# A change to a kernel

A Trainium2 kernel in Tile for eight cores. Each change is traced through the code before it is run; then its result is given, and at the end why.

## The inputs

From the reference program:

~~~python
D_MODEL = 1024
BATCH = 1
SEQ = 1024
DEPTH = 1
MIX_WIDTH = D_MODEL
HGRN_WIDTH = MIX_WIDTH // 2
HGRN_HEADS = 4
HGRN_HEAD_DIM = HGRN_WIDTH // HGRN_HEADS
CONV_WIDTH = MIX_WIDTH - HGRN_WIDTH
CONV_GROUPS = 8
CONV_K = 3
FFN_CONV_K = 3
D_FF = 2816
CHUNK = 64
EPS = 1e-6
IN_COLS = 4 * HGRN_WIDTH + 3 * CONV_WIDTH
kernel_name = "hgrn2_shortconv_parallel_hybrid"
_drawn_inputs = setup_float32
def setup_float32(seed: int = 0) -> dict:
    key = jax.random.key(0)
    ks = jax.random.split(key, 14)
    f32 = jnp.float32
    def gain(k, shape):
        return 1.0 + 0.05 * jax.random.normal(k, shape, f32)
    return {
        "x": jax.random.normal(ks[0], (BATCH, SEQ, D_MODEL), f32),
        "lb_param": jax.random.normal(ks[1], (DEPTH, HGRN_WIDTH), f32),
        "w_in": jax.random.normal(ks[2], (DEPTH, D_MODEL, IN_COLS), f32) * D_MODEL ** -0.5,
        "w_out": jax.random.normal(ks[3], (DEPTH, MIX_WIDTH, D_MODEL), f32) * MIX_WIDTH ** -0.5,
        "conv_w": jax.random.normal(ks[4], (DEPTH, CONV_K, CONV_WIDTH), f32) * CONV_K ** -0.5,
        "ffn_w_up": jax.random.normal(ks[5], (DEPTH, D_MODEL, 2 * D_FF), f32) * D_MODEL ** -0.5,
        "ffn_conv_w": jax.random.normal(ks[6], (DEPTH, FFN_CONV_K, 2 * D_FF), f32) * FFN_CONV_K ** -0.5,
        "ffn_w_down": jax.random.normal(ks[7], (DEPTH, D_FF, D_MODEL), f32) * D_FF ** -0.5,
        "hgrn_norm_g": gain(ks[8], (DEPTH, HGRN_WIDTH)),
        "pre_mix_g": gain(ks[9], (DEPTH, D_MODEL)),
        "post_mix_g": gain(ks[10], (DEPTH, D_MODEL)),
        "pre_ffn_g": gain(ks[11], (DEPTH, D_MODEL)),
        "post_ffn_g": gain(ks[12], (DEPTH, D_MODEL)),
    }
def setup_float32(seed=0):
    import zlib
    import numpy as np
    out = dict(_drawn_inputs(seed))
    spreads = {}
    factors = {'hgrn_norm_g': 2.737}
    for name, (base, spread) in spreads.items():
        noise = np.random.default_rng([zlib.crc32(name.encode()), seed]).standard_normal(out[name].shape)
        drawn = base * np.exp(spread * noise) if base else spread * noise
        out[name] = __import__('jax').numpy.asarray(drawn.astype(out[name].dtype))
    for name, factor in factors.items():
        out[name] = (out[name] * factor).astype(out[name].dtype)
    return out
def setup_inputs():
    return {k: jnp.asarray(v).astype(jnp.bfloat16) for k, v in setup_float32(0).items()}
~~~

## The kernel

This version passes the check below. Parts that the changes do not touch are left out, as marked.

~~~python
import ml_dtypes
import numpy as np
import concourse.bass as bass
from concourse import mybir
from concourse.libnrt import PhysicalAddress, get_dma_mask_from_physical, logical_to_physical_core_id
BF = mybir.dt.bfloat16
F32 = mybir.dt.float32
I32 = mybir.dt.int32
AF = mybir.ActivationFunctionType
OP = mybir.AluOpType
ENG = mybir.EngineType
EPS = 1e-6
GROUPS = [list(range(8))]
SENT = 16 * 3 + 32 + 4 + 16 + 64 + 32 + 24
LEVELS = (0, 1, 2, 4, 8, 16)
def input_shard_spec():
    return {}
def p2p(tc, cc, moves, waits=None, done=None):
    for arm in tc.SwitchCoreId([ENG.Pool], n=128):
        me, base, node = arm.logical % 8, arm.logical - arm.logical % 8, int(arm) // 128
        legs = []
        for d, dst, src, sem, n in moves(me):
            phys = logical_to_physical_core_id(base + d, node, trn_type="TRN2")
            legs.append((get_dma_mask_from_physical(arm.pa.phys, phys), phys, dst, src, sem, n))
        taken, transfers = 0, []
        for reach, phys, dst, src, sem, n in sorted(legs, key=lambda leg: bin(leg[0]).count("1")):
            free = [i for i in range(16) if (reach & ~taken) >> i & 1][:n]
            assert len(free) == n
            mask = sum(1 << i for i in free)
            taken |= mask
            to = bass.Dst(dst, rid=arm.pa.rid, pnc=PhysicalAddress.from_phys(phys).pnc, write_sem=sem.sem)
            transfers.append(bass.RemoteDMATransfer(
                dma_engine_mask=mask, srcs=[src], dsts=[to], alu_op=bass.HOSTGEN_ALU_COPY))
        if transfers:
            cc.remote_dma_fused(transfers, local_sem=done)
        for sem, inc, acquired in (waits(me) if waits else ()):
            cc.wait_inc(sem, inc, acquire=acquired, block_collective=not acquired)
def level_masks():
    s = np.arange(128)[:, None] % 32
    t = np.arange(32)[None, :]
    out = [(s == t)]
    for m in LEVELS[1:]:
        out.append((s // (2 * m) == t // (2 * m)) & (s // m % 2 == 0) & (t // m % 2 == 1))
    return np.stack(out, 1).astype(ml_dtypes.bfloat16)
def kernel(tc, ins, outs):
    nc = tc.nc
    V, S, T, G = nc.vector, nc.scalar, nc.tensor, nc.gpsimd
    x, w_in, w_out = ins["x"][0], ins["w_in"][0], ins["w_out"][0]
    w_up, w_dn = ins["ffn_w_up"][0], ins["ffn_w_down"][0]
    pid = nc.partition_id()
    q, e = pid // 2, pid % 2
    ident_d = nc.inline_tensor(np.eye(128, dtype=ml_dtypes.bfloat16), name="c_ident")
    lmask_d = nc.inline_tensor(level_masks(), name="c_lmask")
    flags = np.zeros((8, 128, 14), np.float32)
    for r in range(8):
        for j in range(3):
            flags[r, :, 2 * j:2 * j + 2] = j < r // 2
# ... lines 58 to 61 left out
    with tc.sbuf_pool(name="sb", bufs=1) as sb, tc.sbuf_pool(name="wk", bufs=2) as wk, \
            tc.sbuf_pool(name="uw", bufs=3) as uw, \
            tc.psum_pool(name="ps", bufs=7) as pp, tc.psum_pool(name="pw", bufs=1) as pw, \
            tc.manual_schedule(engines={ENG.PE, ENG.Activation, ENG.DVE, ENG.Pool, ENG.SP}):
        def psum(shape, dt=F32):
            return pp.tile(shape, dt, name="bank", tag="bank")
        bulk, depth = [], 4
        def load(out, in_, pieces=2):
            n = out.shape[1]
            pieces = min(n, pieces)
            cuts = [n * i // pieces for i in range(pieces + 1)]
            for a, b in zip(cuts, cuts[1:]):
                i = nc.sync.dma_start(out=out[:, a:b], in_=in_[:, a:b])
                if len(bulk) >= depth:
                    after(i, bulk[-depth])
                bulk.append(i)
        def after(late, early):
            tc.add_manual_dep(late.ins, early.ins.name, mybir.DependencyInfo(
                mybir.DependencyClass.Sync, mybir.DependencyReason.DATA), reason="bound the loads in flight")
        eps = sb.tile([128, 1], F32, name="eps")
        V.memset(eps[:], EPS)
        probe = sb.tile([128, 1], F32, name="probe")
        S.activation(out=probe[:], in_=eps[:], func=AF.Sqrt)
        xt = sb.tile([128, 2, 1024], BF, name="xt", tag="xt")
        xh = sb.tile([128, 1024], BF, name="xh", tag="xh")
        for t in range(2):
            nc.sync.dma_start(out=xt[:, t, :], in_=x[bass.ds(q * 256 + 128 * t, 128), :])
        ident = sb.tile([128, 128], BF, name="ident")
        S.dma_start(out=ident[:], in_=ident_d[:, :])
        S.dma_start(out=xh[0:2, :], in_=x[bass.ds((q * 256 + 1022) % 1024, 2), :])
        vrow1 = sb.tile([8, 128], BF, name="vrow1")
        S.dma_start(out=vrow1[:], in_=ins["pre_mix_g"][0].rearrange("(k p) -> k p", p=128))
        def load_cols(name, col):
            t = sb.tile([128, 8, 256], BF, name=name, tag=name)
            load(t[:], w_in[:, bass.ds(e * 256 + col, 256)].rearrange("(k p) c -> p k c", p=128))
            return t
        wf = load_cols("wf", 512)
        wq = load_cols("wq", 0)
        flag = sb.tile([128, 14], F32, name="flag")
        G.dma_start(out=flag[:], in_=flag_d[bass.ds(pid, 1), :, :].rearrange("a p f -> p (a f)"))
        vrow = sb.tile([82, 128], BF, name="vrow")
        G.dma_start(out=vrow[0:8, :], in_=ins["pre_ffn_g"][0].rearrange("(k p) -> k p", p=128))
        G.dma_start(out=vrow[8:10, :], in_=ins["hgrn_norm_g"][0, bass.ds(e * 256, 256)].rearrange("(k p) -> k p", p=128))
        wi = load_cols("wi", 1024)
        for t in range(3):
            G.dma_start(out=vrow[10 + 2 * t:12 + 2 * t, :],
                              in_=ins["conv_w"][0, t, bass.ds(e * 256, 256)].rearrange("(k p) -> k p", p=128))
        lmask = sb.tile([128, 6, 32], BF, name="lmask")
        G.dma_start(out=lmask[:], in_=lmask_d[:, :, :])
        wg = load_cols("wg", 1536)
        for t in range(3):
            for half in range(2):
                r0 = 16 + 33 * half + 11 * t
                G.dma_start(out=vrow[r0:r0 + 11, :],
                                  in_=ins["ffn_conv_w"][0, t, bass.ds(e * 1408 + 2816 * half, 1408)].rearrange("(k p) -> k p", p=128))
        xo = sb.tile([128, 2, 1024], BF, name="xo", tag="xt")
        wgc = load_cols("wgc", 2560)
        wch = load_cols("wch", 3072)
        wgb = load_cols("wgb", 2048)
        depth = 2
        wo = sb.tile([128, 8, 1024], BF, name="wo")
        for i, row in enumerate((512 + e * 256, e * 256, 768 - e * 256, 256 - e * 256)):
            load(wo[:, 2 * i:2 * i + 2, :], w_out[bass.ds(row, 256), :].rearrange("(k p) c -> p k c", p=128))
        nc.sync.dma_start(out=xo[:, 0, :], in_=x[bass.ds(pid * 128, 128), :])
        gpm = sb.tile([128, 1024], BF, name="gpm")
        load(gpm[:], ins["post_mix_g"][0:1, :].to_broadcast([128, 1024]), 1)
        depth = 3
        up = []
        for a, b in ((0, 2), (2, 4), (4, 6), (6, 8), (8, 11)):
            pair = []
            for half in range(2):
                t = sb.tile([128, 8, (b - a) * 128], BF, name=f"wu{a}_{half}")
                load(t[:], w_up[:, bass.ds(e * 1408 + 2816 * half + a * 128, (b - a) * 128)].rearrange("(k p) c -> p k c", p=128))
                pair.append(t)
            up += [(pair, i - a) for i in range(a, b)]
        wd = []
        for i, old in enumerate(("wf", "wq", "wi", "wg", "wgc", "wch")):
            t = sb.tile([128, 4, 512], BF, name=f"wd{i}", tag=old)
            a = 4 * i
            for lo, hi, base in ((0, 11, e * 1408), (11, 22, (1 - e) * 1408 - 1408)):
                j0, j1 = max(a, lo), min(a + 4, hi)
                if j0 < j1:
                    load(t[:, j0 - a:j1 - a, :], w_dn[bass.ds(base + j0 * 128, (j1 - j0) * 128), bass.ds(e * 512, 512)]
                         .rearrange("(k p) c -> p k c", p=128))
            wd.append(t)
        gpf = sb.tile([128, 1024], BF, name="gpf", tag="xh")
        load(gpf[:, 0:512], ins["post_ffn_g"][0:1, bass.ds(e * 512, 512)].to_broadcast([128, 512]), 1)
        st_tx = sb.tile([128, 130], F32, name="st_tx")
        st_rx = sb.tile([128, 4, 130], F32, name="st_rx")
        mxc = sb.tile([128, 2, 128], BF, name="mxc")
        mxh = sb.tile([128, 2, 128], BF, name="mxh")
        h2o = sb.tile([128, 8, 128], BF, name="h2o")
        h2p = sb.tile([128, 8, 128], BF, name="h2p")
        hl_tx = sb.tile([128, 16], BF, name="hl_tx")
        hl_rx = sb.tile([128, 2, 16], BF, name="hl_rx")
        xr = sb.tile([128, 2, 512], BF, name="xr")
        act = sb.tile([128, 11, 256], BF, name="act")
        act_rx = sb.tile([128, 11, 256], BF, name="act_rx")
        sy_tx = [sb.tile([128, 1], F32, name=f"sy_tx{t}") for t in range(2)]
        sy_rx = [sb.tile([128, 1], F32, name=f"sy_rx{t}") for t in range(2)]
        o_rx = [sb.tile([128, 4, 2, 512], BF, name="o_rx0"),
                sb.tile([128, 2, 4, 2, 256], BF, name="o_rx1")]
        zero_w = sb.tile([128, 512], BF, name="zero_w")
        V.memset(zero_w[:], 0.0)
        ones_w = sb.tile([128, 128], BF, name="ones_w")
        V.memset(ones_w[:], 1.0)
        suf = sb.tile([128, 2, 256], BF, name="suf")
        V.memset(suf[:, :, 255:256], 1.0)
        sc = sb.tile([128, 2, 2, 128], BF, name="sc")
        G.memset(sc[:], 0.0)
        wj = sb.tile([128, 3, 2], F32, name="wj")
        G.memset(wj[:, 2, :], 1.0)
        warm = pw.tile([128, 512], F32, name="warm")
        def spin(n):
            for _ in range(n):
                T.matmul(warm[:], lhsT=zero_w[:, 0:128], rhs=zero_w[:], start=True, stop=True)
        def rstd_act(ss, n, cols=1, name="ra"):
            r = wk.tile([128, cols], F32, name=f"{name}{cols}")[:]
            S.activation(out=r, in_=ss, func=AF.Sqrt, scale=1.0 / n, bias=eps[:])
            V.reciprocal(r, r)
            return r
        def rstd_parts(squares, n, name):
            parts = wk.tile([128, 3], F32, name=f"{name}p")
            squares(0, parts[:, 0:1])
            V.tensor_scalar(out=parts[:, 2:3], in0=parts[:, 0:1], scalar1=1.0 / n, scalar2=EPS, op0=OP.mult, op1=OP.add)
            squares(1, parts[:, 1:2])
            r = wk.tile([128, 1], F32, name=f"{name}r")[:]
            S.activation(out=r, in_=parts[:, 1:2], func=AF.Sqrt, scale=1.0 / n, bias=parts[:, 2:3])
            return r
        with tc.collective(replica_groups=GROUPS, sems=17, shared_outs=[
                st_rx[:], mxc[:], mxh[:], h2p[:], hl_rx[:], xr[:], act_rx[:], sy_rx[0][:], sy_rx[1][:], o_rx[0][:], o_rx[1][:]]) as cc:
            (sem_st, sem_mc, sem_mh, sem_h0, sem_h1, sem_hl, sem_x, sem_a0, sem_a1, sem_a2, sem_a3, sem_s0, sem_s1,
             sem_o0, sem_o1, sem_o2, sem_out) = cc.sems
            def send(moves):
                p2p(tc, cc, moves, done=sem_out)
            def swap(src, dst, sem):
                send(lambda r: [(r ^ 1, dst, src, sem, 16)])
                cc.wait_inc(sem, 16, acquire=[dst])
            spin(9)
            vps = psum([128, 8], BF)
            T.transpose(vps[:], vrow1[:], ident[0:8, 0:8])
            gmix = sb.tile([128, 8], F32, name="gmix")
            hT = sb.tile([128, 8, 260], BF, name="hT", tag="hT")
            junk = sb.tile([128, 1024], BF, name="junk")
            part = sb.tile([128, 2, 3], F32, name="part")
            rx = sb.tile([128, 2], F32, name="rx")
            sqx = wk.tile([128, 1024], BF, name="mg")
            dgx = [sb.tile([128, 128], BF, name=f"dgx{t}") for t in range(2)]
            def x_squares(t):
                S.activation(out=junk[:, 0:512], in_=xt[:, t, 0:512], func=AF.Square, accum_out=part[:, t, 0:1])
                V.scalar_tensor_tensor(out=sqx[:, 0:512], in0=xt[:, t, 512:1024], scalar=1.0, in1=xt[:, t, 512:1024], op0=OP.mult, op1=OP.mult, accum_out=part[:, t, 1:2])
                V.tensor_scalar(out=part[:, t, 2:3], in0=part[:, t, 1:2], scalar1=1.0 / 1024, scalar2=EPS, op0=OP.mult, op1=OP.add)
                S.activation(out=rx[:, t:t + 1], in_=part[:, t, 0:1], func=AF.Sqrt, scale=1.0 / 1024, bias=part[:, t, 2:3])
            def x_diag(t):
                V.reciprocal(rx[:, t:t + 1], rx[:, t:t + 1])
                V.tensor_scalar(out=dgx[t][:], in0=ident[:], scalar1=rx[:, t:t + 1], scalar2=None, op0=OP.mult)
            def x_transposes(t):
                tp = [psum([128, 4, 128]) for _ in range(2)]
                for k in range(8):
                    T.matmul(tp[k // 4][:, k % 4, :], lhsT=xt[:, t, 128 * k:128 * k + 128], rhs=dgx[t][:], start=True, stop=True)
                return tp
            def x_evac(eng, t, i, tp):
                c0 = 2 + 128 * t
                if eng is V:
                    V.tensor_tensor(out=hT[:, 4 * i:4 * i + 4, c0:c0 + 128], in0=tp[i][:],
                                    in1=gmix[:, 4 * i:4 * i + 4].unsqueeze(2).to_broadcast([128, 4, 128]), op=OP.mult)
                    return
                for k in range(4 * i, 4 * i + 4):
                    S.activation(out=hT[:, k, c0:c0 + 128], in_=tp[i][:, k - 4 * i, :], func=AF.Copy, scale=gmix[:, k:k + 1])
            tph = psum([128, 8, 2], BF)
            for k in range(8):
                T.transpose(tph[:, k, :], xh[0:2, 128 * k:128 * k + 128], ident[0:2, 0:2])
            sqh = sb.tile([128, 8, 2], BF, name="sqh")
            x_squares(0)
            S.activation(out=sqh[:], in_=tph[:], func=AF.Square)
            x_diag(0)
            V.tensor_copy(gmix[:], vps[:])
            spin(4)
            tp0 = x_transposes(0)
            x_squares(1)
            for k in range(4):
                S.activation(out=hT[:, k, 2:130], in_=tp0[0][:, k, :], func=AF.Copy, scale=gmix[:, k:k + 1])
            ssh = psum([128, 2])
            for k in range(8):
                T.matmul(ssh[:], lhsT=ones_w[:], rhs=sqh[:, k, :], start=k == 0, stop=k == 7)
            rh = wk.tile([128, 2], F32, name="rh")
            x_diag(1)
            x_evac(V, 0, 1, tp0)
            spin(2)
            tp1 = x_transposes(1)
            S.activation(out=rh[:], in_=ssh[:], func=AF.Sqrt, scale=1.0 / 1024, bias=eps[:])
            x_evac(V, 1, 0, tp1)
            x_evac(S, 1, 1, tp1)
            S.activation(out=probe[:], in_=eps[:], func=AF.Sigmoid)
            xg = sb.tile([128, 8, 2], F32, name="xg")
            P1f = sb.tile([128, 512], F32, name="P1")
            P = {1: P1f}
            P1 = P1f[:].rearrange("p (h s) -> p h s", h=2)
            K1 = sb.tile([128, 2, 256], BF, name="K1")
            def feat(w, h):
                ps = psum([128, 256])
                for k in range(8):
                    T.matmul(ps[:], lhsT=w[:, k, 128 * h:128 * h + 128], rhs=hT[:, k, 2:258], start=k == 0, stop=k == 7)
                return ps
            V.reciprocal(rh[:], rh[:])
            V.tensor_tensor(out=xg[:], in0=tph[:], in1=gmix[:].unsqueeze(2).to_broadcast([128, 8, 2]), op=OP.mult)
            V.tensor_tensor(out=hT[:, :, 0:2], in0=xg[:], in1=rh[:].unsqueeze(1).to_broadcast([128, 8, 2]), op=OP.mult)
            fps = [psum([128, 256]) for _ in range(2)]
            for t in range(2):
                for h in range(2):
                    for k in range(8):
                        T.matmul(fps[h][:, 128 * t:128 * t + 128], lhsT=wf[:, k, 128 * h:128 * h + 128], rhs=hT[:, k, 2 + 128 * t:130 + 128 * t], start=k == 0, stop=k == 7)
            for h in range(2):
                S.activation(out=P1[:, h, :], in_=fps[h][:], func=AF.Sigmoid)
            for h in range(2):
                S.activation(out=K1[:, h, :], in_=fps[h][:], func=AF.Sigmoid, scale=-1.0)
            Qz = sb.tile([128, 2, 256], BF, name="Qz")
            gz = sb.tile([128, 2, 256], BF, name="gz")
            vv = sb.tile([128, 2, 256], BF, name="vv")
            K256 = sb.tile([128, 2, 256], BF, name="K256")
            kt = sb.tile([128, 4, 128], BF, name="kt")
            def values(t):
                ps = psum([128, 256])
                for k in range(8):
                    T.matmul(ps[:], lhsT=hT[:, k, 2 + 128 * t:130 + 128 * t], rhs=wi[:, k, :], start=k == 0, stop=k == 7)
                S.activation(out=vv[:, t, :], in_=ps[:], func=AF.Copy, scale=float(128 ** -0.5))
            def suffix(h):
                V.tensor_tensor_scan(out=suf[:, h, 254::-1], data0=P1[:, h, 255:0:-1], data1=P1[:, h, 255:0:-1], initial=1.0, op0=OP.mult, op1=OP.bypass)
            K, Q = {1: K1[:]}, {0: Qz[:]}
            def siblings(m, side):
                pv = P[m][:].rearrange("p (n two) -> p n two", two=2)
                return pv[:, :, side].unsqueeze(2).to_broadcast([128, 256 // m, m])
            def block(ap, m, side):
                return ap.rearrange("p h s -> p (h s)").rearrange("p (n two m) -> p n two m", two=2, m=m)[:, :, side, :]
            def p_level(m):
                pv = P[m][:].rearrange("p (n two) -> p n two", two=2)
                P[2 * m] = sb.tile([128, 256 // m], F32, name=f"P{2 * m}")
                V.tensor_tensor(out=P[2 * m][:], in0=pv[:, :, 0], in1=pv[:, :, 1], op=OP.mult)
            def copy_on(eng, out, in_):
                if eng is S:
                    S.activation(out=out, in_=in_, func=AF.Copy)
                else:
                    eng.tensor_copy(out, in_)
            def k_level(m):
                new = sb.tile([128, 2, 256], BF, name=f"K{2 * m}")[:]
                G.tensor_tensor(out=block(new, m, 0), in0=block(K[m], m, 0), in1=siblings(m, 1), op=OP.mult)
                G.tensor_copy(block(new, m, 1), block(K[m], m, 1))
                K[2 * m] = new
            def q_level(m, cp=S):
                new = sb.tile([128, 2, 256], BF, name=f"Q{max(1, 2 * m)}")[:]
                if m == 0:
                    V.tensor_tensor(out=new, in0=Q[0], in1=P1, op=OP.mult)
                    Q[1] = new
                    return
                V.tensor_tensor(out=block(new, m, 1), in0=block(Q[m], m, 1), in1=siblings(m, 0), op=OP.mult)
                copy_on(cp, block(new, m, 0), block(Q[m], m, 0))
                Q[2 * m] = new
            def fine_scores(t):
                fine = psum([128, 6, 2, 32])
                for i, m in enumerate(LEVELS):
                    for h in range(2):
                        for b in range(0, 128, 32):
                            ts = slice(128 * t + b, 128 * t + b + 32)
                            T.matmul(fine[b:b + 32, i, h, :], lhsT=K[max(m, 1)][:, h, ts], rhs=Q[m][:, h, ts], start=True, stop=True)
                return fine
            def coarse_scores():
                coarse = psum([128, 2, 2, 128])
                for t in range(2):
                    for m in (32, 64):
                        for h in range(2):
                            for b in range(0, 128, 2 * m):
                                T.matmul(coarse[b:b + m, t, h, b + m:b + 2 * m], lhsT=K[m][:, h, 128 * t + b:128 * t + b + m],
                                         rhs=Q[m][:, h, 128 * t + b + m:128 * t + b + 2 * m], start=True, stop=True)
                return coarse
            def far_scores(coarse):
                for m in (32, 64):
                    for b in range(0, 128, 2 * m):
                        S.activation(out=sc[b:b + m, :, :, b + m:b + 2 * m], in_=coarse[b:b + m, :, :, b + m:b + 2 * m], func=AF.Copy)
            def near_scores(fine):
                lv = wk.tile([128, 6, 2, 2, 32], BF, name="lv", bufs=1)
                for t in range(2):
                    V.tensor_tensor(out=lv[:, :, t], in0=fine[t][:], in1=lmask[:].unsqueeze(2).to_broadcast([128, 6, 2, 32]), op=OP.mult)
                V.tensor_tensor(out=lv[:, 0:3], in0=lv[:, 0:3], in1=lv[:, 3:6], op=OP.add)
                V.tensor_tensor(out=lv[:, 0], in0=lv[:, 0], in1=lv[:, 1], op=OP.add)
                V.tensor_tensor(out=lv[:, 0], in0=lv[:, 0], in1=lv[:, 2], op=OP.add)
                for b in range(0, 128, 32):
                    copy_on(S if b % 64 else V, sc[b:b + 32, :, :, b:b + 32], lv[b:b + 32, 0])
            mixc = sb.tile([128, 2, 2, 128], BF, name="mixc")
            mixh = sb.tile([128, 2, 2, 128], BF, name="mixh")
            pr = sb.tile([128, 2, 258], BF, name="pr")
            taps = sb.tile([128, 6, 128], BF, name="taps")
            def conv_mm(w, c, lo):
                ps = psum([128, 258 - lo])
                for k in range(8):
                    T.matmul(ps[:], lhsT=w[:, k, 128 * c:128 * c + 128], rhs=hT[:, k, lo:258], start=k == 0, stop=k == 7)
                return ps
            def conv_taps(c):
                ps = psum([128, 256])
                for tap in range(3):
                    T.matmul(ps[:], lhsT=taps[:, 2 * tap + c, :], rhs=pr[:, c, tap:tap + 256], start=tap == 0, stop=tap == 2)
                return ps
            def heads(t, qs, sx):
                ot = psum([128, 2, 128])
                for h in range(2):
                    v = [vv[:, i, 128 * h:128 * h + 128] for i in range(2)]
                    terms = [(qs[:, h, :], sj[:, j, h, :]) for j in range(3)] + [(sc[:, t, h, :], v[t])]
                    if t:
                        terms.append((sx[:, h, :], v[0]))
                    for i, (a, b) in enumerate(terms):
                        T.matmul(ot[:, h, :], lhsT=a, rhs=b, start=i == 0, stop=i == len(terms) - 1)
                return ot
            def head_norm(ot):
                hs = sb.tile([128, 4], F32, name="hs")
                for t in range(2):
                    for h in range(2):
                        sq = wk.tile([128, 128], BF, name="sq")
                        S.activation(out=sq[:], in_=ot[t][:, h, :], func=AF.Square, accum_out=hs[:, 2 * t + h:2 * t + h + 1])
                r = rstd_act(hs[:], 128, cols=4)
                on = sb.tile([128, 2, 2, 128], BF, name="on")
                for h in range(2):
                    V.tensor_scalar(out=on[:, 0, h, :], in0=ot[0][:, h, :], scalar1=r[:, h:h + 1], scalar2=None, op0=OP.mult)
                    S.activation(out=on[:, 1, h, :], in_=ot[1][:, h, :], func=AF.Copy, scale=r[:, 2 + h:3 + h])
                return on
            def head_transposes(on):
                otp = psum([128, 2, 256], BF)
                for t in range(2):
                    for h in range(2):
                        T.transpose(otp[:, h, 128 * t:128 * t + 128], on[:, t, h, :], ident[:])
                return otp
            def halves(ap):
                return ap.rearrange("p (t s) -> p t s", t=2)
            def head_gate(otp):
                for h in range(2):
                    V.scalar_tensor_tensor(out=mixh[:, :, h, :], in0=halves(otp[:, h, :]), scalar=vec[:, 8 + h:9 + h],
                                           in1=halves(gz[:, h, :]), op0=OP.mult, op1=OP.mult)
            def deal(src, dst, sem):
                send(lambda r: [(r ^ 1, dst[:], src[:, 1 - r % 2], sem, 16)])
                cc.wait_inc(sem, 16, acquire=[dst[:]])
            def project(pair, lhs, w0, first=False, last=False):
                for c in range(2):
                    for k in range(2):
                        T.matmul(pair[c][:], lhsT=lhs(k), rhs=wo[:, w0 + k, 512 * c:512 * c + 512],
                                 start=first and k == 0, stop=last and k == 1)
            def own(mix):
                flat = mix[:].rearrange("p t c s -> p (t c s)")
                return lambda k: flat[:, bass.ds(e * 256 + 128 * k, 128)]
            def other(mx):
                return lambda k: mx[:, k, :]
            h2B = sb.tile([128, 8, 134], BF, name="h2B")
            xb = sb.tile([128, 1024], BF, name="xb")
            class mid_norm:
                def __init__(self, pair):
                    self.pair = pair
                def scale(self):
                    pair = self.pair
                    mg = wk.tile([128, 1024], BF, name="mg")
                    def mix_squares(c, out):
                        cs = slice(512 * c, 512 * c + 512)
                        S.activation(out=junk[:, cs], in_=pair[c][:], func=AF.Square, accum_out=out)
                        if c == 0:
                            V.tensor_tensor(out=mg[:, cs], in0=pair[c][:], in1=gpm[:, cs], op=OP.mult)
# ... lines 423 to 429 left out
                    def residual_squares(c, out):
                        cs = slice(512 * c, 512 * c + 512)
                        S.activation(out=junk[:, cs], in_=xb[:, cs], func=AF.Square, accum_out=out)
                    r2 = rstd_parts(residual_squares, 1024, "r2")
                    S.activation(out=probe[:], in_=eps[:], func=AF.Silu)
                    V.reciprocal(r2, r2)
                    dg = wk.tile([128, 128], BF, name="dg2")
                    V.tensor_scalar(out=dg[:], in0=ident[:], scalar1=r2, scalar2=None, op0=OP.mult)
                    return dg
            def mid_transposes(dg):
                groups = ((0, 4, V), (4, 7, S), (7, 8, V))
                for a, b, eng in groups:
                    tp = psum([128, b - a, 128])
                    for k in range(a, b):
                        T.matmul(tp[:, k - a, :], lhsT=xb[:, 128 * k:128 * k + 128], rhs=dg[:], start=True, stop=True)
                    if eng is V:
                        V.tensor_tensor(out=h2o[:, a:b, :], in0=tp[:], in1=vec[:, a:b].unsqueeze(2).to_broadcast([128, b - a, 128]), op=OP.mult)
                        continue
                    for k in range(a, b):
                        S.activation(out=h2o[:, k, :], in_=tp[:, k - a, :], func=AF.Copy, scale=vec[:, k:k + 1])
            pending = []
            NA, LAST = 4, 2
            def ffn_mm(i, rhs, n):
                pair, j = up[i]
                ps = []
                for half in range(2):
                    bank = psum([128, n])
                    for k in range(8):
                        T.matmul(bank[:], lhsT=pair[half][:, k, 128 * j:128 * j + 128], rhs=rhs[:, k, :], start=k == 0, stop=k == 7)
                    ps.append(bank)
                return ps
            def ffn_steps(i, rhs, n, outs_):
                m = n - 2
                cw = [[vec[:, 16 + 33 * half + 11 * tap + i:17 + 33 * half + 11 * tap + i] for tap in range(3)] for half in range(2)]
                st = {}
                def first():
                    ps = st["ps"] = ffn_mm(i, rhs, n)
                    u0 = st["u0"] = uw.tile([128, 2, 258], F32, name="u0")
                    S.activation(out=u0[:, 0, 0:m], in_=ps[0][:, 0:m], func=AF.Copy, scale=cw[0][0])
                    S.activation(out=u0[:, 1, 0:m], in_=ps[1][:, 0:m], func=AF.Copy, scale=cw[1][0])
                    V.scalar_tensor_tensor(out=u0[:, 0, 0:m], in0=ps[0][:, 1:m + 1], scalar=cw[0][1], in1=u0[:, 0, 0:m], op0=OP.mult, op1=OP.add)
                def second():
                    ps, u0 = st["ps"], st["u0"]
                    V.scalar_tensor_tensor(out=u0[:, 1, 0:m], in0=ps[1][:, 1:m + 1], scalar=cw[1][1], in1=u0[:, 1, 0:m], op0=OP.mult, op1=OP.add)
                    V.scalar_tensor_tensor(out=u0[:, 0, 0:m], in0=ps[0][:, 2:m + 2], scalar=cw[0][2], in1=u0[:, 0, 0:m], op0=OP.mult, op1=OP.add)
                def third():
                    ps, u0 = st["ps"], st["u0"]
                    uv = uw.tile([128, 258], BF, name="uv")
                    V.scalar_tensor_tensor(out=uv[:, 0:m], in0=ps[1][:, 2:m + 2], scalar=cw[1][2], in1=u0[:, 1, 0:m], op0=OP.mult, op1=OP.add)
                    pending.append((u0, uv, m, outs_))
                return [first, second, third]
            def ffn_finish():
                u0, uv, m, outs_ = pending.pop(0)
                sg = wk.tile([128, 258], BF, name="sg")
                S.activation(out=sg[:, 0:m], in_=u0[:, 0, 0:m], func=AF.Silu)
                for a, b, dst_ in outs_:
                    G.tensor_tensor(out=dst_, in0=sg[:, a:b], in1=uv[:, a:b], op=OP.mult)
            def ffn(i, rhs, n, outs_):
                for step in ffn_steps(i, rhs, n, outs_):
                    step()
                while len(pending) > 1:
                    ffn_finish()
            def tokens(i, tile, a, n):
                return act[:, i, bass.ds(tile * 128 + a, n)]
            def ffn_first(i):
                return ffn_steps(i, h2o, 128, [(0, 126, tokens(i, e, 2, 126))])
            suffix(0)
            k_level(1)
            suffix(1)
            for h in range(2):
                V.tensor_tensor(out=K256[:, h, :], in0=K1[:, h, :], in1=suf[:, h, :], op=OP.mult)
            p_level(1)
            k_level(2)
            p_level(2)
            k_level(4)
            p_level(4)
            k_level(8)
            for h in range(2):
                ps = feat(wq, h)
                S.activation(out=Qz[:, h, :], in_=ps[:], func=AF.Silu)
            ktp = psum([128, 4, 128], BF)
            for h in range(2):
                for t in range(2):
                    T.transpose(ktp[:, 2 * h + t, :], K256[:, h, 128 * t:128 * t + 128], ident[:])
            V.tensor_copy(kt[:], ktp[:])
            V.tensor_tensor(out=st_tx[:, 128:130].unsqueeze(2), in0=suf[:, :, 0:1], in1=P1[:, :, 0:1], op=OP.mult)
            q_level(0)
            q_level(1)
# ... lines 518 to 527 left out
            gps = [feat(wg, 0)]
            dst = psum([128, 2, 128])
            for h in range(2):
                for t in range(2):
                    T.matmul(dst[:, h, :], lhsT=kt[:, 2 * h + t, :], rhs=vv[:, t, 128 * h:128 * h + 128], start=t == 0, stop=t == 1)
            S.activation(out=st_tx[:, 0:128].bitcast(BF), in_=dst[:].rearrange("p a b -> p (a b)"), func=AF.Copy)
            send(lambda r: [(2 * j + r % 2, st_rx[:, r // 2, :], st_tx[:], sem_st, 4) for j in range(4)])
            cc.wait_inc(sem_st, 16, acquire=[st_rx[:]])
            k_level(64)
            gps.append(feat(wg, 1))
# ... lines 538 to 540 left out
            q_level(32, cp=V)
            vps2 = psum([128, 82], BF)
            T.transpose(vps2[:], vrow[:], ident[0:82, 0:82])
            vec = sb.tile([128, 82], F32, name="vec")
            pc = [conv_mm(wgc, 0, 0)]
            q_level(64, cp=V)
            for h in range(2):
                S.activation(out=gz[:, h, :], in_=gps[h][:], func=AF.Silu)
            S.activation(out=vec[:], in_=vps2[:], func=AF.Copy)
            S.activation(out=probe[:], in_=eps[:], func=AF.Sqrt)
            Qs = sb.tile([128, 2, 128], BF, name="Qs")
            for h in range(2):
                S.activation(out=Qs[:, h, :], in_=Q[128][:, h, 128:256], func=AF.Copy, scale=P[128][:, 2 * h:2 * h + 1])
            coarse = coarse_scores()
            sxp = psum([128, 2, 128])
            for h in range(2):
                T.matmul(sxp[:, h, :], lhsT=K[128][:, h, 0:128], rhs=Q[128][:, h, 128:256], start=True, stop=True)
            pj = sb.tile([128, 3, 2], F32, name="pj")
            sj = sb.tile([128, 3, 2, 128], BF, name="sj")
            G.tensor_tensor(out=pj[:], in0=st_rx[:, 0:3, 128:130], in1=flag[:, 0:6].rearrange("p (j h) -> p j h", h=2), op=OP.mult)
            G.tensor_tensor(out=pj[:], in0=pj[:], in1=flag[:, 6:12].rearrange("p (j h) -> p j h", h=2), op=OP.add)
            G.tensor_copy(wj[:, 1, :], pj[:, 2, :])
# ... lines 563 to 565 left out
            sx = sb.tile([128, 2, 128], BF, name="sx")
            S.activation(out=sx[:], in_=sxp[:], func=AF.Copy)
            near_scores(fine)
            for j in range(3):
                for h in range(2):
                    part = st_rx[:, j, 64 * h:64 * h + 64].bitcast(BF)
                    if h == 0:
                        V.tensor_scalar(out=sj[:, j, h, :], in0=part, scalar1=pj[:, j, h:h + 1], scalar2=None, op0=OP.mult)
                    else:
                        S.activation(out=sj[:, j, h, :], in_=part, func=AF.Copy, scale=pj[:, j, h:h + 1])
            pc.append(conv_mm(wgc, 1, 0))
            gc = sb.tile([128, 2, 258], BF, name="gc", tag="gc")
            for c in range(2):
                S.activation(out=gc[:, c, :], in_=pc[c][:], func=AF.Copy)
            ph = [conv_mm(wch, 0, 0)]
            ot = [heads(0, Q[128][:, :, 0:128], None), heads(1, Qs, sx)]
# ... lines 582 to 592 left out
            bb = sb.tile([128, 2, 258], BF, name="bb", tag="gc")
# ... lines 594 to 610 left out
            for i, sem in enumerate((sem_h0, sem_h1)):
                send(lambda r: [(r ^ 1, h2p[:, 4 * i:4 * i + 4], h2o[:, 4 * i:4 * i + 4], sem, 16)])
                cc.wait_inc(sem, 16, acquire=[h2p[:, 4 * i:4 * i + 4]])
            V.tensor_scalar(out=hl_tx[:].rearrange("p (k t) -> p k t", t=2), in0=h2o[:, :, 126:128], scalar1=flag[:, 13:14], scalar2=None, op0=OP.mult)
            send(lambda r: [((r + 1) % 8, hl_rx[:, 0], hl_tx[:], sem_hl, 2), ((r + 2) % 8, hl_rx[:, 1], hl_tx[:], sem_hl, 2)] if r % 2 else
                [(r, hl_rx[:, 1], hl_tx[:], sem_hl, 2), (r + 1, hl_rx[:, 0], hl_tx[:], sem_hl, 2)])
            cc.wait_inc(sem_hl, 4, acquire=[hl_rx[:]])
            h2 = sb.tile([128, 8, 260], BF, name="h2", tag="hT")
            G.tensor_copy(h2[:, :, 2:130], h2o[:])
# ... lines 620 to 629 left out
            send(lambda r: [(2 * (r // 2) + c, xr[:, r % 2], xb[:, 512 * c:512 * c + 512], sem_x, 8) for c in range(2)])
            cc.wait_inc(sem_x, 16, acquire=[xr[:]])
            def send_act(a, b, sem):
                swap(act[:, a:b, :], act_rx[:, a:b, :], sem)
# ... lines 634 to 649 left out
            def down(t):
                sources = [(act, 0), (act_rx, 11)]
                terms = [(src, k, w + k) for ks in (range(NA, 11), range(LAST), range(LAST, NA)) for src, w in sources for k in ks]
                early, late = terms[:LAST - NA], terms[LAST - NA:]
                ps = [psum([128, 256]) for _ in range(2)]
                steps = [(c, *term) for some in (early, late) for c in range(2) for term in some]
                if t:
                    steps.sort(key=lambda step: step[0])
                for c, src, k, w in steps:
                    T.matmul(ps[c][:], lhsT=src[:, k, 128 * t:128 * t + 128], rhs=wd[w // 4][:, w % 4, 256 * c:256 * c + 256],
                             start=w == NA, stop=w == 11 + NA - 1)
                return ps
            rows = outs[0][0].rearrange("(q t p) d -> t p q d", t=2, p=128)
            def last_norm(t, y, sem):
                part = sb.tile([128, 2], F32, name=f"part{t}")
                yg = wk.tile([128, 1024], BF, name="mg")
# ... lines 666 to 672 left out
                tot = sb.tile([128, 1], F32, name=f"tot{t}")
                V.tensor_tensor(out=tot[:], in0=sy_tx[t][:], in1=sy_rx[t][:], op=OP.add)
                return yg, rstd_act(tot[:], 1024)
            o_tx = [sb.tile([128, 512], BF, name=f"o_tx{t}") for t in range(2)]
            def finish(t, yg, r, a, b):
                if a == 0:
                    V.tensor_scalar(out=yg[:, 0:512], in0=yg[:, 0:512], scalar1=r, scalar2=None, op0=OP.mult)
                V.tensor_tensor(out=o_tx[t][:, a:b], in0=yg[:, a:b], in1=xr[:, t, a:b], op=OP.add)
                return o_tx[t][:, a:b]
            def to_rank0(src, dst, sem):
                send(lambda r: [(0, dst(r), src, sem, 8)] if r else [])
# ... lines 684 to 703 left out
~~~

## The check

Each version is built for the chip and then run in the instruction-level simulator with its race detector on. The run must end, and the outputs must be finite and agree with the reference within bounds. A version can fail by a data race, a semaphore race, a deadlock, NaN or inf, wrong values, a read of memory that it has not written, or a refusal by the build. The simulator fills memory that was never written with NaN and refuses most reads of bytes that still belong to an earlier tile. Tile gives a tile its slot at its first write; tiles of one tag take their slots in the order in which the code first writes them, while other ready work may be reordered; a deadlock over slots is found when the kernel is built. The race detector takes semaphore waits and drains, with what follows from them, as order. Queue order serves between TensorE's matmuls and transposes, except in the row-tile case below; on another engine it does not order a compute instruction's write after an earlier compute instruction's read, whatever the distance. It also counts as data races, when nothing orders them, two engines on one PSUM bank and 32-partition quadrant, reads included; two matmuls from different row tiles of one tiling mode into one bank and quadrant; and two Pool instructions in which different Q7 cores both read or both write the same 16 partitions, the cores being counted from each operand's start partition. A wait on an engine's compute instruction covers its earlier compute instructions. Most reads of SBUF or PSUM bytes last written under another tensor's name are refused, padding included.

## Change 1, to the kernel above

~~~diff
--- before.py
+++ after.py
@@ -11,10 +11,10 @@
 ENG = mybir.EngineType
 EPS = 1e-6
 GROUPS = [list(range(8))]
-SENT = 16 * 3 + 32 + 4 + 16 + 64 + 32 + 24
+SENT = 16 * 3 + 32 + 4 + 16 + 64 + 32 + 24 + 4
 LEVELS = (0, 1, 2, 4, 8, 16)
 def input_shard_spec():
-    return {}
+    return {"x": (None, ("core_a", "core_b"), None)}
 def p2p(tc, cc, moves, waits=None, done=None):
     for arm in tc.SwitchCoreId([ENG.Pool], n=128):
         me, base, node = arm.logical % 8, arm.logical - arm.logical % 8, int(arm) // 128
@@ -47,8 +47,6 @@
     V, S, T, G = nc.vector, nc.scalar, nc.tensor, nc.gpsimd
     x, w_in, w_out = ins["x"][0], ins["w_in"][0], ins["w_out"][0]
     w_up, w_dn = ins["ffn_w_up"][0], ins["ffn_w_down"][0]
-    pid = nc.partition_id()
-    q, e = pid // 2, pid % 2
     ident_d = nc.inline_tensor(np.eye(128, dtype=ml_dtypes.bfloat16), name="c_ident")
     lmask_d = nc.inline_tensor(level_masks(), name="c_lmask")
     flags = np.zeros((8, 128, 14), np.float32)
@@ -66,12 +64,12 @@
         def psum(shape, dt=F32):
             return pp.tile(shape, dt, name="bank", tag="bank")
         bulk, depth = [], 4
-        def load(out, in_, pieces=2):
+        def load(out, in_, pieces=2, eng=nc.sync):
             n = out.shape[1]
             pieces = min(n, pieces)
             cuts = [n * i // pieces for i in range(pieces + 1)]
             for a, b in zip(cuts, cuts[1:]):
-                i = nc.sync.dma_start(out=out[:, a:b], in_=in_[:, a:b])
+                i = eng.dma_start(out=out[:, a:b], in_=in_[:, a:b])
                 if len(bulk) >= depth:
                     after(i, bulk[-depth])
                 bulk.append(i)
@@ -83,19 +81,19 @@
         probe = sb.tile([128, 1], F32, name="probe")
         S.activation(out=probe[:], in_=eps[:], func=AF.Sqrt)
         xt = sb.tile([128, 2, 1024], BF, name="xt", tag="xt")
-        xh = sb.tile([128, 1024], BF, name="xh", tag="xh")
         for t in range(2):
-            nc.sync.dma_start(out=xt[:, t, :], in_=x[bass.ds(q * 256 + 128 * t, 128), :])
+            nc.sync.dma_start(out=xt[:, t, :], in_=x[128 * t:128 * t + 128, :])
         ident = sb.tile([128, 128], BF, name="ident")
-        S.dma_start(out=ident[:], in_=ident_d[:, :])
-        S.dma_start(out=xh[0:2, :], in_=x[bass.ds((q * 256 + 1022) % 1024, 2), :])
+        nc.sync.dma_start(out=ident[:], in_=ident_d[:, :])
         vrow1 = sb.tile([8, 128], BF, name="vrow1")
-        S.dma_start(out=vrow1[:], in_=ins["pre_mix_g"][0].rearrange("(k p) -> k p", p=128))
-        def load_cols(name, col):
+        nc.sync.dma_start(out=vrow1[:], in_=ins["pre_mix_g"][0].rearrange("(k p) -> k p", p=128))
+        pid = nc.partition_id()
+        q, e = pid // 2, pid % 2
+        def load_cols(name, col, eng=nc.sync):
             t = sb.tile([128, 8, 256], BF, name=name, tag=name)
-            load(t[:], w_in[:, bass.ds(e * 256 + col, 256)].rearrange("(k p) c -> p k c", p=128))
+            load(t[:], w_in[:, bass.ds(e * 256 + col, 256)].rearrange("(k p) c -> p k c", p=128), eng=eng)
             return t
-        wf = load_cols("wf", 512)
+        wf = load_cols("wf", 512, eng=S)
         wq = load_cols("wq", 0)
         flag = sb.tile([128, 14], F32, name="flag")
         G.dma_start(out=flag[:], in_=flag_d[bass.ds(pid, 1), :, :].rearrange("a p f -> p (a f)"))
@@ -103,17 +101,14 @@
         G.dma_start(out=vrow[0:8, :], in_=ins["pre_ffn_g"][0].rearrange("(k p) -> k p", p=128))
         G.dma_start(out=vrow[8:10, :], in_=ins["hgrn_norm_g"][0, bass.ds(e * 256, 256)].rearrange("(k p) -> k p", p=128))
         wi = load_cols("wi", 1024)
-        for t in range(3):
-            G.dma_start(out=vrow[10 + 2 * t:12 + 2 * t, :],
-                              in_=ins["conv_w"][0, t, bass.ds(e * 256, 256)].rearrange("(k p) -> k p", p=128))
+        G.dma_start(out=vrow[10:16, :],
+                    in_=ins["conv_w"][0, :, bass.ds(e * 256, 256)].rearrange("t (k p) -> t k p", p=128))
         lmask = sb.tile([128, 6, 32], BF, name="lmask")
         G.dma_start(out=lmask[:], in_=lmask_d[:, :, :])
         wg = load_cols("wg", 1536)
-        for t in range(3):
-            for half in range(2):
-                r0 = 16 + 33 * half + 11 * t
-                G.dma_start(out=vrow[r0:r0 + 11, :],
-                                  in_=ins["ffn_conv_w"][0, t, bass.ds(e * 1408 + 2816 * half, 1408)].rearrange("(k p) -> k p", p=128))
+        for half in range(2):
+            G.dma_start(out=vrow[16 + 33 * half:49 + 33 * half, :],
+                        in_=ins["ffn_conv_w"][0, :, bass.ds(e * 1408 + 2816 * half, 1408)].rearrange("t (k p) -> t k p", p=128))
         xo = sb.tile([128, 2, 1024], BF, name="xo", tag="xt")
         wgc = load_cols("wgc", 2560)
         wch = load_cols("wch", 3072)
@@ -122,7 +117,7 @@
         wo = sb.tile([128, 8, 1024], BF, name="wo")
         for i, row in enumerate((512 + e * 256, e * 256, 768 - e * 256, 256 - e * 256)):
             load(wo[:, 2 * i:2 * i + 2, :], w_out[bass.ds(row, 256), :].rearrange("(k p) c -> p k c", p=128))
-        nc.sync.dma_start(out=xo[:, 0, :], in_=x[bass.ds(pid * 128, 128), :])
+        nc.sync.dma_start(out=xo[:, 0, :], in_=x[bass.ds(e * 128, 128), :])
         gpm = sb.tile([128, 1024], BF, name="gpm")
         load(gpm[:], ins["post_mix_g"][0:1, :].to_broadcast([128, 1024]), 1)
         depth = 3
@@ -144,10 +139,12 @@
                     load(t[:, j0 - a:j1 - a, :], w_dn[bass.ds(base + j0 * 128, (j1 - j0) * 128), bass.ds(e * 512, 512)]
                          .rearrange("(k p) c -> p k c", p=128))
             wd.append(t)
-        gpf = sb.tile([128, 1024], BF, name="gpf", tag="xh")
+        gpf = sb.tile([128, 1024], BF, name="gpf")
         load(gpf[:, 0:512], ins["post_ffn_g"][0:1, bass.ds(e * 512, 512)].to_broadcast([128, 512]), 1)
         st_tx = sb.tile([128, 130], F32, name="st_tx")
         st_rx = sb.tile([128, 4, 130], F32, name="st_rx")
+        hx_tx = sb.tile([128, 16], BF, name="hx_tx")
+        hx_rx = sb.tile([128, 16], BF, name="hx_rx")
         mxc = sb.tile([128, 2, 128], BF, name="mxc")
         mxh = sb.tile([128, 2, 128], BF, name="mxh")
         h2o = sb.tile([128, 8, 128], BF, name="h2o")
@@ -168,7 +165,7 @@
         suf = sb.tile([128, 2, 256], BF, name="suf")
         V.memset(suf[:, :, 255:256], 1.0)
         sc = sb.tile([128, 2, 2, 128], BF, name="sc")
-        G.memset(sc[:], 0.0)
+        V.memset(sc[:], 0.0)
         wj = sb.tile([128, 3, 2], F32, name="wj")
         G.memset(wj[:, 2, :], 1.0)
         warm = pw.tile([128, 512], F32, name="warm")
@@ -188,16 +185,16 @@
             r = wk.tile([128, 1], F32, name=f"{name}r")[:]
             S.activation(out=r, in_=parts[:, 1:2], func=AF.Sqrt, scale=1.0 / n, bias=parts[:, 2:3])
             return r
-        with tc.collective(replica_groups=GROUPS, sems=17, shared_outs=[
-                st_rx[:], mxc[:], mxh[:], h2p[:], hl_rx[:], xr[:], act_rx[:], sy_rx[0][:], sy_rx[1][:], o_rx[0][:], o_rx[1][:]]) as cc:
-            (sem_st, sem_mc, sem_mh, sem_h0, sem_h1, sem_hl, sem_x, sem_a0, sem_a1, sem_a2, sem_a3, sem_s0, sem_s1,
+        with tc.collective(replica_groups=GROUPS, sems=18, shared_outs=[
+                hx_rx[:], st_rx[:], mxc[:], mxh[:], h2p[:], hl_rx[:], xr[:], act_rx[:], sy_rx[0][:], sy_rx[1][:], o_rx[0][:], o_rx[1][:]]) as cc:
+            (sem_hx, sem_st, sem_mc, sem_mh, sem_h0, sem_h1, sem_hl, sem_x, sem_a0, sem_a1, sem_a2, sem_a3, sem_s0, sem_s1,
              sem_o0, sem_o1, sem_o2, sem_out) = cc.sems
             def send(moves):
                 p2p(tc, cc, moves, done=sem_out)
             def swap(src, dst, sem):
                 send(lambda r: [(r ^ 1, dst, src, sem, 16)])
                 cc.wait_inc(sem, 16, acquire=[dst])
-            spin(9)
+            spin(7)
             vps = psum([128, 8], BF)
             T.transpose(vps[:], vrow1[:], ident[0:8, 0:8])
             gmix = sb.tile([128, 8], F32, name="gmix")
@@ -228,32 +225,21 @@
                     return
                 for k in range(4 * i, 4 * i + 4):
                     S.activation(out=hT[:, k, c0:c0 + 128], in_=tp[i][:, k - 4 * i, :], func=AF.Copy, scale=gmix[:, k:k + 1])
-            tph = psum([128, 8, 2], BF)
-            for k in range(8):
-                T.transpose(tph[:, k, :], xh[0:2, 128 * k:128 * k + 128], ident[0:2, 0:2])
-            sqh = sb.tile([128, 8, 2], BF, name="sqh")
-            x_squares(0)
-            S.activation(out=sqh[:], in_=tph[:], func=AF.Square)
-            x_diag(0)
+            for t in range(2):
+                x_squares(t)
+            S.activation(out=probe[:], in_=eps[:], func=AF.Sigmoid)
+            for t in range(2):
+                x_diag(t)
             V.tensor_copy(gmix[:], vps[:])
-            spin(4)
             tp0 = x_transposes(0)
-            x_squares(1)
-            for k in range(4):
-                S.activation(out=hT[:, k, 2:130], in_=tp0[0][:, k, :], func=AF.Copy, scale=gmix[:, k:k + 1])
-            ssh = psum([128, 2])
-            for k in range(8):
-                T.matmul(ssh[:], lhsT=ones_w[:], rhs=sqh[:, k, :], start=k == 0, stop=k == 7)
-            rh = wk.tile([128, 2], F32, name="rh")
-            x_diag(1)
-            x_evac(V, 0, 1, tp0)
-            spin(2)
             tp1 = x_transposes(1)
-            S.activation(out=rh[:], in_=ssh[:], func=AF.Sqrt, scale=1.0 / 1024, bias=eps[:])
+            x_evac(V, 0, 0, tp0)
+            x_evac(S, 0, 1, tp0)
             x_evac(V, 1, 0, tp1)
-            x_evac(S, 1, 1, tp1)
-            S.activation(out=probe[:], in_=eps[:], func=AF.Sigmoid)
-            xg = sb.tile([128, 8, 2], F32, name="xg")
+            x_evac(V, 1, 1, tp1)
+            G.tensor_copy(hx_tx[:].rearrange("p (k t) -> p k t", t=2), hT[:, :, 256:258])
+            send(lambda r: [((r + 2) % 8, hx_rx[:], hx_tx[:], sem_hx, 4)])
+            cc.wait_inc(sem_hx, 4, acquire=[hx_rx[:]])
             P1f = sb.tile([128, 512], F32, name="P1")
             P = {1: P1f}
             P1 = P1f[:].rearrange("p (h s) -> p h s", h=2)
@@ -263,9 +249,6 @@
                 for k in range(8):
                     T.matmul(ps[:], lhsT=w[:, k, 128 * h:128 * h + 128], rhs=hT[:, k, 2:258], start=k == 0, stop=k == 7)
                 return ps
-            V.reciprocal(rh[:], rh[:])
-            V.tensor_tensor(out=xg[:], in0=tph[:], in1=gmix[:].unsqueeze(2).to_broadcast([128, 8, 2]), op=OP.mult)
-            V.tensor_tensor(out=hT[:, :, 0:2], in0=xg[:], in1=rh[:].unsqueeze(1).to_broadcast([128, 8, 2]), op=OP.mult)
             fps = [psum([128, 256]) for _ in range(2)]
             for t in range(2):
                 for h in range(2):
@@ -502,6 +485,7 @@
             k_level(2)
             p_level(2)
             k_level(4)
+            G.tensor_copy(hT[:, :, 0:2], hx_rx[:].rearrange("p (k t) -> p k t", t=2))
             p_level(4)
             k_level(8)
             for h in range(2):
~~~

### Trace

1. The hunks in order.
- `SENT` gains 4, and `input_shard_spec` shards dim 1 of x over `core_a`, `core_b`.
- `pid`, `q`, `e` are computed later. `load` and `load_cols` take an engine.
- `xh` and its load go, and `xt` is read from local rows. `ident` and `vrow1` move to the sync queue, and `wf` to S.
- The `conv_w` and `ffn_conv_w` rows of `vrow` come in one and two DMAs instead of three and six.
- `xo` is read from `e * 128`, and `gpf` loses tag `xh`.
- `hx_tx`, `hx_rx` and `sem_hx` are new (17 to 18 semaphores). The memset of `sc` goes from G to V, and spin falls from 9 to 7.
- The halo block (`tph`, `sqh`, `ssh`, `rh`, `xg`) goes. Squares, diagonals, transposes and evacuations are reordered. A halo send is added, and G writes `hT[:, :, 0:2]` after `k_level(4)`.

2. Row indices. Before, core 5 (q=2, e=1) read `xt` from rows 512..767 and `xo` from 640..767. With four shards of 256 rows, shard 2 is 512..767, so local rows 0..255 and `e * 128` = 128 give the same data. Core 0 reads 0..255 and 0..127; core 7 reads 768..1023 and 896..1023. This needs two axes of total size 4, ordered so that `pid // 2` picks the shard. The axis sizes are not printed, but the two names and the local rows agree with one another. A residual doubt remains. No other printed line reads x.

3. Late `pid`. Is it used before it is made? `x[128 * t:...]`, `ident` and `vrow1` use constants; the first use is in `load_cols("wf", 512, eng=S)`, after the assignment. The `flags` loop uses `r`. Lines 58 to 61 are left out and may only be supposed not to need `pid`.

4. Bounded loads. `wf` puts two S DMAs in `bulk`, `wq` two sync DMAs. The first `wi` piece has `len(bulk)` 4 and waits on `bulk[-4]`, the first `wf` piece; the second waits on the second `wf` piece. S's queue ahead of `wf` holds only the Sqrt on `probe`, which needs V's memset of `eps`. No wait there leads back to sync. `add_manual_dep` names a Sync dependency, so crossing engines is covered. Plain DMAs may issue from S.

5. Merged `vrow` loads. `conv_w[0, :, ds(e*256,256)]` is [3, 256], viewed as [3, 2, 128]; row (t, k) is element 2t+k, and the destination is `vrow[10:16]`, six rows. Old: rows 10+2t, 11+2t. First (0,0) to 10, middle (1,0) to 12, last (2,1) to 15: equal. For `ffn_conv_w`, [3, 11, 128] goes to 33 rows: half 1, t=2, k=10 goes to 16+33+22+10 = 81, as before. Is [6, 128] against [3, 2, 128] legal? Element counts agree (768; 4224), and every last run is 128 contiguous elements. The Trainium skill, on how many DMA engines serve a copy, looks at the slowest dim of each side separately, so unlike dims are meaningful to the hardware. The SBUF side as written steps partitions in dim 0 only, which meets the DMA page's warning about later dims stepping partitions. Whether the builder insists on equal shapes is not shown. This is the main refusal risk, and it stays open at low weight.

6. Slots. `xh` (2048 bytes per partition) shared a slot with `gpf`; now `gpf` holds 2048 alone. `hx_tx` and `hx_rx` add 32 bytes each, while `sqh` (32), `xg` (64) and two `rh` buffers (8 each) go. Growth is nil or alignment only.

7. PSUM. Tag `bank` has 7 slots. First writes: `vps` 1, `tp0` 2, `tp1` 2, `fps` 2, total 7. `vps` is read by `V.tensor_copy(gmix[:], vps[:])`, after which it is released; `tph` and `ssh` no longer hold slots. `x_evac` uses `tp0[0]` on V, `tp0[1]` on S, both `tp1` on V. These are separate banks, so V and S do not meet. Later tiles reuse slots whose readers precede them in program order, so no slot cycle.

8. Norm order. `x_squares(0)` then `(1)` write shared `junk` on S and shared `sqx` on V, outputs nobody reads; Tile tracks their write after write. Columns `part[:, t, 0:3]` and `rx[:, t]` differ by t. For each t, S's Sqrt precedes V's reciprocal, then `dgx[t]`, then PE. `gmix` is written before any `x_evac`. S's order is squares, Sqrt, Sigmoid on `probe`, then Copy: no forward wait.

9. The sent halo. `hT[:, :, 256:258]` is the end of columns 130..257. Both `x_evac(V, 1, 0, tp1)` (k 0..3) and `x_evac(V, 1, 1, tp1)` (k 4..7) write it before the G copy, in code order. `hx_tx` is [128, 16], viewed [128, 8, 2]: legal SBUF operands on G. The transfer carries the same tile view. Does Pool issue order suffice between copy and transfer? Pool queue order alone does not prove it, but the `hx_tx` read is declared as a source of `cc.remote_dma_fused`, and Tile generates the semaphore.

10. Counts. One leg with n=4 to `(r + 2) % 8`: core 0 to 2, core 3 to 5, core 7 to 1. Each core has exactly one sender, so `sem_hx` reaches 4 and the wait is for 4. The state send also uses 4 engines per leg, four legs, waiting 16, so each engine counts one. `sem_out` gets 4 more: `SENT` plus 4. No other send names `sem_hx`. The tuple unpacks 18 names from `sems=18`: 14 through `sem_s1` (hx, st, mc, mh, h0, h1, hl, x, a0..a3, s0, s1) and four on the next line. The assert asks for four free engines on a leg; the state send reaches the same core with four taken beside others, so four are found.

11. Deadlock among cores. Every core sends from data of its own before its Pool waits, so the ring of cores of equal parity cannot close. Pool work behind the wait (`k_level(1)` on) is not needed for any core's send.

12. The received halo. `hx_rx` is in `shared_outs` and acquired by the wait, so the G copy reads landed bytes under that name. It writes `hT[:, :, 0:2]`, whose first readers are `conv_mm(..., 0, 0)`, later in code. `feat` and `values` read from column 2, disjoint from the write. Lines 518 to 527 are left out but come after the copy. Values: core 2 receives rows 254 and 255 of core 0, normalised and times `gmix`; the old code computed the same rows itself. Core 0 receives rows 1022, 1023 from core 6, as the old `% 1024` load gave, so any later masking sees the same data. Rounding to bf16 happens once, at `hT`.

13. Remaining. `V.memset(sc)` precedes `far_scores` and `near_scores`, which write sub-blocks tracked through the tile. `ones_w` loses its printed reader, which harms nothing. `xo` keeps tag `xt` and waits for `xt`'s transposes; those need `ident`, `vrow1`, ahead of it on sync.

14. Weighing. No printed line leads to a failure. The riskiest new access is the G copy into `hT[:, :, 0:2]`, closed by `cc.wait_inc(sem_hx, 4, acquire=[hx_rx[:]])` and its place before the first `conv_mm`. What could still fail is a builder check on unequal DMA shapes, then the shard axes. A pass is forecast.

Verdict before the run: it passes the check (chance of passing: 80 in 100).

### Result

The version passed the check.

## Why change 1 passed

A near version read memory that it had not written, or went out of bounds:

~~~text
concourse.bass_interp.WorkerFailure: Worker process crashed during simulation: 1 (exit code 1), 2 (exit code 1), 3 (exit code 1), 4 (exit code 1), 5 (exit code 1), 6 (exit code 1), 7 (exit code 1), 8 (exit code 1)
Worker 1 raised ValueError: vrow_137: access pattern [[256, 3], [1, 256]] at element offset 1280, with 2-byte elements, spans bytes [0, 512) of each partition, counted from the tensor's first byte there, but the tensor's bytes there are [0, 256). On trn2 a run past the end does not wrap into the next partition: it lands on whatever is allocated after the tensor in the same one. Keep the access inside the tensor, or allocate one tensor that covers the whole range
[cut]
~~~

From that version to this one:

~~~diff
--- before.py
+++ after.py
@@ -102,5 +102,5 @@
         G.dma_start(out=vrow[8:10, :], in_=ins["hgrn_norm_g"][0, bass.ds(e * 256, 256)].rearrange("(k p) -> k p", p=128))
         wi = load_cols("wi", 1024)
-        G.dma_start(out=vrow[10:16, :].rearrange("(t k) p -> t k p", t=3),
+        G.dma_start(out=vrow[10:16, :],
                     in_=ins["conv_w"][0, :, bass.ds(e * 256, 256)].rearrange("t (k p) -> t k p", p=128))
         lmask = sb.tile([128, 6, 32], BF, name="lmask")
@@ -108,5 +108,5 @@
         wg = load_cols("wg", 1536)
         for half in range(2):
-            G.dma_start(out=vrow[16 + 33 * half:49 + 33 * half, :].rearrange("(t k) p -> t k p", t=3),
+            G.dma_start(out=vrow[16 + 33 * half:49 + 33 * half, :],
                         in_=ins["ffn_conv_w"][0, :, bass.ds(e * 1408 + 2816 * half, 1408)].rearrange("t (k p) -> t k p", p=128))
         xo = sb.tile([128, 2, 1024], BF, name="xo", tag="xt")
~~~

The place most likely to break is the merged `conv_w` load into `vrow`. The destination is `vrow[10:16, :]`: six partitions of 128 bf16 elements, 256 bytes each, with the partition step in dim 0 only. The source `"t (k p) -> t k p"` is [3, 2, 128], also 768 elements. Element (t, k) is number 2t + k in order, so it lands in row 10 + 2t + k, as the three old DMAs placed it.

The near version differs only in `.rearrange("(t k) p -> t k p", t=3)` on the destination, in both merged loads. Its message gives `[[256, 3], [1, 256]]` at offset 1280, which is row 10 times 128. Dim 0 steps two rows, and k and p have merged into one run of 256 elements, 512 bytes, where the tensor has 256 bytes per partition. The rule is in the message and on the skill page about DMA: the partition comes from dim 0 alone, and a run past the row's end stays in that partition. The same view in the `ffn_conv_w` load would give runs of 11 × 128 = 1408 elements; the part of the message shown names only the first load.

The passing version also shows that a two-dim destination of equal element count is accepted beside the three-dim source.

On a chip. No chip run of this version is shown, and a pass in the simulator leaves that open.

The trace in hindsight. Step 5 decided it: it named the dim 0 rule and matched 768 and 4224 elements, though step 14 ranked the halo copy as riskier. The result settles its doubt about unlike DMA shapes and step 2's about the shard axes.

Step 11 is false in "Pool work behind the wait (`k_level(1)` on)", and "before its Pool waits" is true only of the wait at the reader of `hx_rx`, not of the `cc.wait_inc` line. `cc.wait_inc` without block_collective executes nothing and holds no engine; accesses to `hx_rx` wait. Its reader, `G.tensor_copy(hT[:, :, 0:2], ...)`, stands after `k_level(4)`, so Pool work from `k_level(8)` on is behind it. "Not needed for any core's send" is also too wide: those levels feed the scores and later sends. It holds for the halo send, which precedes the copy on every core.

Step 12 is false in "Rounding to bf16 happens once, at `hT`". The sent halo comes through `dgx`, a BF tile, so the reciprocal root is rounded to bf16 there first, where the old halo code kept `rh` in F32; the pass shows that the values stayed within the bounds.

Step 3 rested on left-out lines for `flag_d`.

To carry over. When several row loads are merged into one DMA, check that the SBUF side still steps partitions in dim 0 only, and that each run fits the tensor's bytes in one partition; put the split into (t, k) on the DRAM side.
